# A change to a kernel

A Trainium2 kernel in Tile. Each change is traced through the code before it is run; then its result is given, and at the end why.

## The reference

~~~python
import jax, jax.numpy as jnp
from jax import lax
import numpy as np
D_MODEL = 1024
BATCH = 1
SEQ = 1024
DEPTH = 1
GM_WIDTH = D_MODEL
GM_GROUPS = 8
GM_GROUP_DIM = GM_WIDTH // GM_GROUPS
GM_CHUNK = 128
SSM_D_INNER = 2 * D_MODEL
SSM_HEAD_DIM = 64
SSM_HEADS = SSM_D_INNER // SSM_HEAD_DIM
SSM_GROUPS = 8
SSM_HEADS_PER_GROUP = SSM_HEADS // SSM_GROUPS
SSM_STATE = 128
SSM_CONV = 4
SSM_CHUNK = 128
SSM_CONV_DIM = SSM_D_INNER + 2 * SSM_GROUPS * SSM_STATE
N_BRANCH = 2
SPLITS = (
    GM_WIDTH,
    2 * GM_WIDTH,
    3 * GM_WIDTH,
    3 * GM_WIDTH + SSM_D_INNER,
    3 * GM_WIDTH + SSM_D_INNER + SSM_CONV_DIM,
    3 * GM_WIDTH + SSM_D_INNER + SSM_CONV_DIM + SSM_HEADS,
    3 * GM_WIDTH + SSM_D_INNER + SSM_CONV_DIM + SSM_HEADS + D_MODEL,
)
N_IN = 3 * GM_WIDTH + SSM_D_INNER + SSM_CONV_DIM + SSM_HEADS + N_BRANCH * D_MODEL
EPS = 1e-6
kernel_name = "hybrid_gmlp_ssd_gated_merge"
def rms_norm(x, w):
    xf = x.astype(jnp.float32)
    y = xf * lax.rsqrt(jnp.mean(xf * xf, axis=-1, keepdims=True) + EPS)
    return (y * w.astype(jnp.float32)).astype(x.dtype)
def layer_norm(x, w, b):
    xf = x.astype(jnp.float32)
    mu = jnp.mean(xf, axis=-1, keepdims=True)
    var = jnp.mean(jnp.square(xf - mu), axis=-1, keepdims=True)
    y = (xf - mu) * lax.rsqrt(var + EPS)
    return (y * w.astype(jnp.float32) + b.astype(jnp.float32)).astype(x.dtype)
def spatial_gating(u, v, ln_w, ln_b, w_s, b_s):
    b, s, _ = v.shape
    v = layer_norm(v, ln_w, ln_b)
    v = v.reshape(b, s // GM_CHUNK, GM_CHUNK, GM_GROUPS, GM_GROUP_DIM)
    mask = jnp.tril(jnp.ones((GM_CHUNK, GM_CHUNK), dtype=bool))
    w = jnp.where(mask[None], w_s, jnp.zeros_like(w_s))
    mixed = jnp.einsum('gts,bnsgd->bntgd', w, v) + b_s.T[None, None, :, :, None]
    return u * mixed.reshape(b, s, GM_WIDTH)
def causal_depthwise_conv(x, w, bias):
    k, ch = w.shape
    out = lax.conv_general_dilated(
        x, w[:, None, :], window_strides=(1,), padding=[(k - 1, 0)],
        dimension_numbers=('NWC', 'WIO', 'NWC'), feature_group_count=ch)
    return out + bias
def segsum_exp(a):
    t = a.shape[-1]
    cs = jnp.cumsum(a, axis=-1)
    diff = cs[..., :, None] - cs[..., None, :]
    mask = jnp.tril(jnp.ones((t, t), dtype=bool))
    return jnp.exp(jnp.where(mask, diff, -jnp.inf))
def ssd_scan(x, dt, a, bmat, cmat):
    b, s, h, p = x.shape
    q = SSM_CHUNK
    nc = s // q
    g, r, n = SSM_GROUPS, SSM_HEADS_PER_GROUP, SSM_STATE
    xd = (x * dt[..., None]).reshape(b, nc, q, g, r, p)
    adt = jnp.moveaxis((dt * a).astype(jnp.float32).reshape(b, nc, q, g, r), 2, -1)
    a_cs = jnp.cumsum(adt, axis=-1)
    bc = bmat.reshape(b, nc, q, g, n)
    cc = cmat.reshape(b, nc, q, g, n)
    decay = segsum_exp(adt)
    cb = jnp.einsum('bclgn,bcsgn->bcgls', cc, bc)
    y_diag = jnp.einsum('bcgls,bcgrls,bcsgrp->bclgrp', cb, decay, xd)
    decay_to_end = jnp.exp(a_cs[..., -1:] - a_cs)
    chunk_states = jnp.einsum('bcsgn,bcgrs,bcsgrp->bcgrpn', bc, decay_to_end, xd).astype(jnp.float32)
    chunk_decay = jnp.exp(a_cs[..., -1])
    def step(state, inp):
        cs, cd = inp
        return state * cd[..., None, None] + cs, state
    init = jnp.zeros((b, g, r, p, n), jnp.float32)
    _, prev_states = lax.scan(step, init, (jnp.moveaxis(chunk_states, 1, 0), jnp.moveaxis(chunk_decay, 1, 0)))
    prev_states = jnp.moveaxis(prev_states, 0, 1)
    y_off = jnp.einsum('bclgn,bcgrpn,bcgrl->bclgrp', cc, prev_states, jnp.exp(a_cs))
    return (y_diag + y_off).reshape(b, s, h, p).astype(x.dtype)
def hybrid_layer(x, c, ada_w, ada_b, norm_w, w_in, gm_ln_w, gm_ln_b, gm_ws, gm_bs,
                 conv_w, conv_b, dt_bias, a_log, d_skip, ssm_norm_w, w_proj_a, w_proj_b, w_out):
    b, s, _ = x.shape
    mod = jax.nn.silu(c) @ ada_w + ada_b
    shift, scale, gate = jnp.split(mod, 3, axis=-1)
    h = rms_norm(x, norm_w) * (1 + scale[:, None, :]) + shift[:, None, :]
    proj = h @ w_in
    gm_u, gm_v, gm_z, ssm_z, xbc, dt_raw, g_a, g_b = jnp.split(proj, SPLITS, axis=-1)
    y_a = spatial_gating(jax.nn.gelu(gm_u), jax.nn.gelu(gm_v), gm_ln_w, gm_ln_b, gm_ws, gm_bs) * jax.nn.silu(gm_z)
    xbc = jax.nn.silu(causal_depthwise_conv(xbc, conv_w, conv_b))
    xs, bm, cm = jnp.split(xbc, (SSM_D_INNER, SSM_D_INNER + SSM_GROUPS * SSM_STATE), axis=-1)
    dt = jax.nn.softplus((dt_raw + dt_bias).astype(jnp.float32))
    a = -jnp.exp(a_log.astype(jnp.float32))
    xh = xs.reshape(b, s, SSM_HEADS, SSM_HEAD_DIM)
    y_b = ssd_scan(xh, dt, a, bm.reshape(b, s, SSM_GROUPS, SSM_STATE), cm.reshape(b, s, SSM_GROUPS, SSM_STATE))
    y_b = y_b + xh * d_skip[:, None]
    yz = (y_b.reshape(b, s, SSM_D_INNER) * jax.nn.silu(ssm_z)).reshape(b, s, SSM_GROUPS, SSM_D_INNER // SSM_GROUPS)
    y_b = rms_norm(yz, ssm_norm_w.reshape(SSM_GROUPS, -1)).reshape(b, s, SSM_D_INNER)
    merged = jax.nn.sigmoid(g_a) * (y_a @ w_proj_a) + jax.nn.sigmoid(g_b) * (y_b @ w_proj_b)
    return x + gate[:, None, :] * (merged @ w_out)
def setup_inputs(seed: int = 0) -> dict:
    key = jax.random.key(seed)
    ks = jax.random.split(key, 24)
    nrm = jax.random.normal
    L, D = DEPTH, D_MODEL
    dt0 = jnp.exp(jax.random.uniform(ks[10], (L, SSM_HEADS), minval=np.log(1e-3), maxval=np.log(1e-1)))
    return {
        "x": nrm(ks[0], (BATCH, SEQ, D), jnp.float32),
        "c": nrm(ks[1], (BATCH, D), jnp.float32),
        "ada_w": nrm(ks[2], (L, D, 3 * D), jnp.float32) * D ** -0.5,
        "ada_b": 0.01 * nrm(ks[3], (L, 3 * D), jnp.float32),
        "norm_w": 1.0 + 0.1 * nrm(ks[4], (L, D), jnp.float32),
        "w_in": nrm(ks[5], (L, D, N_IN), jnp.float32) * D ** -0.5,
        "gm_ln_w": 1.0 + 0.1 * nrm(ks[6], (L, GM_WIDTH), jnp.float32),
        "gm_ln_b": 0.01 * nrm(ks[7], (L, GM_WIDTH), jnp.float32),
        "gm_ws": nrm(ks[8], (L, GM_GROUPS, GM_CHUNK, GM_CHUNK), jnp.float32) * GM_CHUNK ** -0.5,
        "gm_bs": 1.0 + 0.1 * nrm(ks[9], (L, GM_GROUPS, GM_CHUNK), jnp.float32),
        "conv_w": nrm(ks[11], (L, SSM_CONV, SSM_CONV_DIM), jnp.float32) * SSM_CONV ** -0.5,
        "conv_b": 0.01 * nrm(ks[12], (L, SSM_CONV_DIM), jnp.float32),
        "dt_bias": dt0 + jnp.log(-jnp.expm1(-dt0)),
        "a_log": jnp.log(jax.random.uniform(ks[13], (L, SSM_HEADS), minval=1.0, maxval=16.0)),
        "d_skip": 1.0 + 0.1 * nrm(ks[14], (L, SSM_HEADS), jnp.float32),
        "ssm_norm_w": 1.0 + 0.1 * nrm(ks[15], (L, SSM_D_INNER), jnp.float32),
        "w_proj_a": nrm(ks[16], (L, GM_WIDTH, D), jnp.float32) * GM_WIDTH ** -0.5,
        "w_proj_b": nrm(ks[17], (L, SSM_D_INNER, D), jnp.float32) * SSM_D_INNER ** -0.5,
        "w_out": nrm(ks[18], (L, D, D), jnp.float32) * D ** -0.5,
        "final_norm_w": 1.0 + 0.1 * nrm(ks[19], (D,), jnp.float32),
    }
def reference(x, c, ada_w, ada_b, norm_w, w_in, gm_ln_w, gm_ln_b, gm_ws, gm_bs, conv_w, conv_b,
              dt_bias, a_log, d_skip, ssm_norm_w, w_proj_a, w_proj_b, w_out, final_norm_w):
    for i in range(DEPTH):
        x = hybrid_layer(x, c, ada_w[i], ada_b[i], norm_w[i], w_in[i], gm_ln_w[i], gm_ln_b[i],
                         gm_ws[i], gm_bs[i], conv_w[i], conv_b[i], dt_bias[i], a_log[i], d_skip[i],
                         ssm_norm_w[i], w_proj_a[i], w_proj_b[i], w_out[i])
    return rms_norm(x, final_norm_w)
_drawn_inputs = setup_inputs
def setup_inputs(seed=0):
    import zlib
    import numpy as np
    out = dict(_drawn_inputs(seed))
    spreads = {}
    factors = {'ada_b': 5.493,
     'gm_ln_w': 3.422,
     'gm_ln_b': 39.527,
     'conv_b': 24.003,
     'd_skip': 20.294,
     'gm_bs': 2.72}
    for name, (base, spread) in spreads.items():
        noise = np.random.default_rng([zlib.crc32(name.encode()), seed]).standard_normal(out[name].shape)
        drawn = base * np.exp(spread * noise) if base else spread * noise
        out[name] = __import__('jax').numpy.asarray(drawn.astype(out[name].dtype))
    for name, factor in factors.items():
        out[name] = (out[name] * factor).astype(out[name].dtype)
    return out
~~~

## The kernel

This version passes the check below. Parts that the changes do not touch are left out, as marked.

~~~python
from contextlib import ExitStack
import concourse.bass as bass
import concourse.tile as tile
from concourse import mybir
from concourse._compat import with_exitstack
from concourse.masks import make_identity
F32 = mybir.dt.float32
F32R = mybir.dt.float32r
I32 = mybir.dt.int32
AF = mybir.ActivationFunctionType
ALU = mybir.AluOpType
PSUM = bass.MemoryType.PSUM
DRAM = bass.MemoryType.DRAM
P = 128
D = 1024
S = 1024
KT = D // P
NCH = S // P
NG = 8
HPG = 4
NH = 32
HD = 64
# ... lines 23 to 35 left out
):
    nc = tc.nc
    V, A, G, PE = nc.vector, nc.scalar, nc.gpsimd, nc.tensor
# ... lines 39 to 43 left out
    def dt_(shape, name):
        return dram.tile(shape, F32, name=name, tag=name)
    acs_d = dt_([NG, 4, HPG, 256], "acs_d")
    rs_d = [dt_([1, S], f"rs_d{g}") for g in range(NG)]
    ms_d = [dt_([1, S], f"ms_d{g}") for g in range(NG)]
    v_d = dt_([NG, P, NCH * P], "v_d")
    ya_d = [dt_([P, S], f"ya_d{g}") for g in range(NG)]
    mt_d = [dt_([P, S], f"mt_d{g}") for g in range(NG)]
    yb_d = [dt_([P, S], f"yb_d{n}") for n in range(2 * NG)]
    wo_d = [dt_([P, 7, 512], f"wo_d{k}") for k in range(4)]
    th_d = dt_([2 * D, S], "th_d")
    dt_d = dt_([P, 512], "dt_d")
    wb_d = [dram.tile([P, 5, 2, 512], F32, name=f"wb_d{k}", tag=f"wb_d{k}") for k in range(KT)]
    s_d = [dt_([P, 4, 6, 256], f"s_d{g}") for g in range(NG)]
    const = ctx.enter_context(tc.tile_pool(name="const", bufs=1))
    def cst(shape, name, dt=F32):
        return const.tile(shape, dt, name=name, tag=name)
    edge = ctx.enter_context(tc.tile_pool(name="edge", bufs=1, side="right"))
    def edg(shape, name):
        return edge.tile(shape, F32, name=name, tag=name)
    pin = tc.keep_in_program_order
    def mm(acc, l, r, first=True, last=True):
        pin(PE.matmul(acc, l, r, start=first, stop=last))
    def tp(dst, src, idn):
        pin(PE.transpose(dst, src, idn))
    def f32(t):
        return t.bitcast(F32)
    def load(dst, src):
        pin(nc.sync.dma_start(dst, src))
    def store(dst, src):
        nc.scalar.dma_start(dst, src)
    ident = cst([P, P], "ident")
    make_identity(nc, ident)
    ones = cst([P, P], "ones")
    G.memset(ones, 1.0)
    tri = cst([P, P], "tri")
    G.affine_select(out=tri, in_=ones, compare_op=ALU.is_ge, fill=0.0, base=0,
                    pattern=[[1, P]], channel_multiplier=-1)
    nhalf = cst([P, NCH], "nhalf")
    V.memset(nhalf, -0.5)
    def rsqrt(dst, v, tmp):
        V.tensor_scalar(dst.bitcast(I32), v.bitcast(I32), -0.5, float(0x5F3759DF),
                        op0=ALU.mult, op1=ALU.add)
        for _ in range(3):
            V.tensor_mul(tmp, dst, dst)
            V.scalar_tensor_tensor(tmp, tmp, -0.5, v, op0=ALU.mult, op1=ALU.mult)
            V.scalar_tensor_tensor(dst, tmp, 1.5, dst, op0=ALU.add, op1=ALU.mult)
    par = cst([P, P], "par")
    par2 = cst([P, P], "par2")
    cwt = cst([P, P], "cwt")
# ... lines 94 to 98 left out
    dthq = cst([P, NCH * NH], "dthq")
    dde = cst([P, NCH * NH], "dde")
    nacs = cst([P, NCH * NH], "nacs")
    cd = cst([P, NCH * NH], "cd")
    ssq = cst([P, NG * NCH + 24], "ssq")
    conv_wt = cwt.rearrange("p (k i) -> p k i", k=4)
# ... lines 105 to 112 left out
    for nm in BN:
        bop[nm] = [[hp.tile([P, 512], F32R, name=f"{nm}{v}{k}", tag=f"{nm}{v}{k}") for k in range(4)] for v in "hl"]
    KS = (0, 4, 1, 5, 2, 6, 3, 7)
# ... lines 116 to 119 left out
    def ax(name, tag="pm"):
        return psum0.tile([P, 512], F32, name=name, tag=tag, bufs=2 if tag == "px" else 1)
# ... lines 122 to 134 left out
    with tc.tile_pool(name="p0", bufs=1, reuse_waits="tile") as p0:
# ... lines 136 to 203 left out
        def matvec(n):
# ... lines 205 to 209 left out
            row = p0.tile([P, 256], F32, name=f"row{n}", tag="row", bufs=2)
            pin(A.copy(row, pm[:, 0:256]))
            mds[n] = row
        def modulation_product(n):
            pm, row = pms[n], mds[n]
# ... lines 215 to 223 left out
        def transposes(n, h):
            k = KS[n]
            px = pxs[n, h] if n + h == 0 else ax(f"px{n}_{h}", "px")
# ... lines 227 to 229 left out
        def rows_of_h(n, h):
            k, md, px = KS[n], mds[n], pxs[n, h]
# ... lines 232 to 318 left out
        for _ in range(6):
# ... lines 320 to 341 left out
        for _ in range(2):
# ... lines 343 to 348 left out
        for _ in start:
# ... lines 350 to 439 left out
                return psum.tile([P, 512], F32, name=name, tag="px", bufs=2)
# ... lines 441 to 443 left out
    def later(delay, f, *a):
        tasks.append((slot[0] + delay, f, a))
# ... lines 446 to 451 left out
    def wt(name, tag, bufs, dt=F32R):
# ... lines 453 to 455 left out
        for nm, col, k0 in (("11", c1, 0), ("21", c2, 0), ("22", c2, 4), ("12", c1, 4)):
# ... lines 457 to 476 left out
    def product(ps, l, bn, first=True):
# ... lines 478 to 484 left out
    def pair(name, ops, done1, done2, after=None, whole=False):
        keep = pin if name in first_c1 and not p2r else lambda i: i
        after = after or (lambda n: None)
# ... lines 488 to 490 left out
        def p2():
# ... lines 492 to 494 left out
        px = psum.tile([P, 512], F32, name=f"x{name}", tag="px", bufs=2)
# ... lines 496 to 499 left out
        py = bank(f"y{name}")
# ... lines 501 to 534 left out
        else:
            pending.append(p4)
# ... lines 537 to 539 left out
    bst = gx.tile([P, NCH, 2, 6], F32, name="bst", tag="bst")
    mv = gx.tile([P, NCH, 2], F32, name="mv", tag="mv")
    vr = gx.tile([P, 3, NCH], F32, name="vr", tag="vr")
    def dt_part1():
        dtt = wide("dtt2")
        load(dtt[:, 0:512], dt_d)
# ... lines 546 to 548 left out
    def dt_part1a(dtt, sm1, sm2):
        v3 = lambda t: t.rearrange("p (a b) -> p a b", a=NCH)
        bc = lambda t: t.unsqueeze(1).to_broadcast([P, NCH, NH])
        n = NCH * NH
# ... lines 553 to 556 left out
        id4 = ident.rearrange("p (h e c) -> p h e c", h=2, e=2)
# ... lines 558 to 562 left out
        V.scalar_tensor_tensor(e, dtr, -1.0, dtr, op0=ALU.mult, op1=ALU.max)
        A.activation(e, e, AF.Exp, scale=-1.0)
# ... lines 565 to 572 left out
    def dt_part1c(e, q, pl, dtr, dth, adt, ms):
        for m in ms:
            V.scalar_tensor_tensor(pl, pl, 1.0 / m, q, op0=ALU.add, op1=ALU.mult)
# ... lines 576 to 579 left out
    def dt_part1d(e, pl, dtr, dth, adt):
        v3 = lambda t: t.rearrange("p (a b) -> p a b", a=NCH)
        bc = lambda t: t.unsqueeze(1).to_broadcast([P, NCH, NH])
        V.scalar_tensor_tensor(pl, pl, 1.0, e, op0=ALU.add, op1=ALU.mult)
        V.tensor_scalar(dtr, dtr, 0.0, 0.5, op0=ALU.max, op1=ALU.mult)
# ... lines 585 to 587 left out
        V.tensor_mul(v3(adt), v3(dth), bc(abc))
        V.tensor_scalar_mul(dthq, dth, 2.0)
        later(8, dt_part2, dth, adt)
    def dt_part2(dth, adt):
        n = NCH * NH
        pa = bank("pacs")
        mm(pa[:, 0:n], tri, adt)
        mm(pa[:, n : 2 * n], ones, adt)
        V.tensor_scalar_mul(nacs, pa[:, 0:n], -1.0)
        A.activation(cd, pa[:, n : 2 * n], AF.Exp)
        V.tensor_add(dde, pa[:, n : 2 * n], nacs)
        A.activation(dde, dde, AF.Exp)
        V.tensor_mul(dde, dde, dthq)
        V.tensor_scalar_max(dthq, dthq, 1e-37)
        A.activation(dthq, dthq, AF.Ln)
        V.tensor_add(dthq, dthq, nacs)
        later(3, dt_part3)
    def dt_part3():
        act = wide("act")[0:NH, :]
        for q in range(2):
            pt = bank(f"pact{q}")
            for i in range(4):
                ch = q * 4 + i
                tp(pt[0:NH, i * P : (i + 1) * P], nacs[:, ch * NH : (ch + 1) * NH], ident)
            V.tensor_scalar_mul(act[:, q * 512 : (q + 1) * 512], pt[0:NH, :], -1.0)
        for g in range(NG):
            store(acs_d[g].rearrange("s h t -> h s t"),
                  act[HPG * g : HPG * (g + 1), :].rearrange("h (s t) -> h s t", s=4))
    def mix_weights():
        load(bsb, gm_bs.rearrange("g t -> (g t)").unsqueeze(0).to_broadcast([P, D]))
        wsn = wide("wsn").rearrange("p (g s) -> p g s", g=NG)
        load(wsn, gm_ws.rearrange("g t s -> t g s"))
        G.affine_select(out=wsn, in_=wsn, compare_op=ALU.is_ge, fill=0.0, base=0,
                        pattern=[[0, NG], [-1, P]], channel_multiplier=1)
        later(4, mix_weights2, wsn)
    def mix_weights2(wsn):
        nonlocal wst
        wst = gx.tile([P, NG, P], F32, name="wst", tag="wst")
        for q in range(2):
            pw = bank(f"pw{q}")
            for i in range(4):
                tp(pw[:, i * P : (i + 1) * P], wsn[:, q * 4 + i, :], ident)
            V.tensor_copy(wst[:, q * 4 : q * 4 + 4, :], pw.rearrange("p (a b) -> p a b", a=4))
        later(3, mix_weights3)
    def parts_of(src, name):
        hi, lo, one = wide(f"{name}h", F32R), wide(f"{name}l", F32R), wide(f"{name}1", F32R)[:, 0:P]
        V.tensor_copy(one, ones)
        A.copy(hi, src)
# ... lines 636 to 639 left out
    def mix_weights4(one, hi, lo):
        for q in range(2):
# ... lines 642 to 644 left out
            for i in range(4):
                g = q * 4 + i
                gs = slice(g * P, (g + 1) * P)
                V.scalar_tensor_tensor(bsb[:, gs], pr[:, i * P : (i + 1) * P], lnb[:, g : g + 1], bsb[:, gs],
                                       op0=ALU.mult, op1=ALU.add)
    gacc = [None]
    def gate_part(ks):
        if gacc[0] is None:
            gacc[0] = wide("gacc")
        for k in ks:
            w = wide(f"ag{k}")
            load(w, ada_w[k * P : (k + 1) * P, 2048:3072])
            if k == 0:
                V.tensor_scalar_mul(gacc[0], w, sc[:, k : k + 1])
            else:
                V.scalar_tensor_tensor(gacc[0], w, sc[:, k : k + 1], gacc[0], op0=ALU.mult, op1=ALU.add)
        if ks[-1] == KT - 1:
            gb = gm.tile([P, D], F32, name="gb", tag="bsb")
            load(gb, ada_b[:, 2048:3072].to_broadcast([P, D]))
# ... lines 664 to 666 left out
    def gate_part3(gb, one, hi, lo):
        for n in range(2):
            pg = bank(f"pg{n}")
            ns = slice(n * 512, (n + 1) * 512)
# ... lines 671 to 729 left out
    def v_block():
        V_OPS = (("p1", "b11", "x"), ("p5", "t1", "y"), ("p6", "t2", "x"), ("p3", "b22", "y"), ("p7", "t3", "x"),
# ... lines 732 to 810 left out
        for u, (nm, k) in enumerate(units):
            _, bn, pn = V_OPS[u // 4]
# ... lines 813 to 820 left out
            for i, n, j in at:
                (bh, bl), (wh, wl) = (bop[bn][v][units[i][1]] for v in range(2)), wops[i]
                l, r = ((bh, wh), (bl, wh), (bh, wl))[n]
                pin(PE.matmul(ps[pn][j], l[:, j * P : (j + 1) * P], r, start=nm in ("p1", "p5", "p2") and n + units[i][1] == 0,
                              stop=n == 2 and k == 3, skip_group_check=nm not in ("p1", "p5", "p2")))
            if u:
                wops.pop(u)
# ... lines 828 to 840 left out
    def v_stats():
        for ch in range(NCH):
# ... lines 843 to 845 left out
        V.scalar_tensor_tensor(vr[:, 2, :], mv[:, :, 0], -1.0, vr[:, 1, :], op0=ALU.mult, op1=ALU.mult)
    vns = {}
    def mix_load(g):
        vns[g] = vn = wide(f"vm{g}")
        load(vn, v_d[g])
        for ch in range(NCH):
            cs = slice(ch * P, (ch + 1) * P)
            A.activation(vn[:, cs], vn[:, cs], AF.Identity, scale=vr[:, 1, ch : ch + 1], bias=vr[:, 2, ch : ch + 1])
    def mix(g):
        vn = vns.pop(g)
        ya = wide(f"ya{g}")
        gs = slice(g * P, (g + 1) * P)
        for q in range(2):
            pm = bank(f"mix{g}_{q}")
# ... lines 860 to 862 left out
            V.scalar_tensor_tensor(
                ya[:, q * 512 : (q + 1) * 512].rearrange("p (a b) -> p a b", a=4),
                pm.rearrange("p (a b) -> p a b", a=4), lnw[:, g : g + 1],
                bsb[:, gs].unsqueeze(1).to_broadcast([P, 4, P]), op0=ALU.mult, op1=ALU.add)
# ... lines 867 to 872 left out
    def u_done(g):
        def done(cu):
            A.activation(cu, cu, AF.Gelu_apprx_tanh)
            V.tensor_mul(cu, cu, vns[g])
            store(ya_d[g], cu)
        return done
    def conv_done(i, g, r):
        def done(cc):
            ac = wide(f"ac{i}")
            A.activation(ac, cc, AF.Identity, scale=conv_wt[:, 3, i : i + 1], bias=conv_bt[:, i : i + 1])
            for s in (1, 2, 3):
                V.scalar_tensor_tensor(ac[:, s:], cc[:, : S - s], conv_wt[:, 3 - s, i : i + 1], ac[:, s:],
                                       op0=ALU.mult, op1=ALU.add)
            A.activation(ac, ac, AF.Silu)
            store(s_d[g][:, :, r, :], ac.rearrange("p (s t) -> p s t", s=4))
        return done
    def z_done(g, j):
        def done(cz):
            A.activation(cz, cz, AF.Silu)
            store(s_d[g][:, :, 4 + j, :], cz.rearrange("p (s t) -> p s t", s=4))
        return done
    def gate_done(i):
        def done(cg):
            A.activation(cg, cg, AF.Tanh, scale=0.5)
            store(th_d[i * P : (i + 1) * P, :], cg)
        return done
    def gcol(i):
        return (COL_GA if i < 8 else COL_GB) + (i % 8) * P
    jobs = []
    convs = []
    for g in range(NG):
        convs.append((f"cb{g}", COL_XBC + (24 + g) * P, COL_XBC + (16 + g) * P,
                      conv_done(24 + g, g, 0), conv_done(16 + g, g, 1), None))
        convs.append((f"x{g}", COL_XBC + 2 * g * P, COL_XBC + (2 * g + 1) * P,
                      conv_done(2 * g, g, 2), conv_done(2 * g + 1, g, 3), None))
    light = []
    for g in range(NG):
        light.append((f"z{g}", COL_Z + 2 * g * P, COL_Z + (2 * g + 1) * P, z_done(g, 0), z_done(g, 1), None))
    gpairs = []
    for i in range(2, 16, 2):
        gpairs.append((f"g{i}", gcol(i), gcol(i + 1), gate_done(i), gate_done(i + 1), None))
    for g in range(NG):
        jobs.append(convs.pop(0))
        jobs.append((f"uz{g}", COL_ZG + g * P, COL_U + g * P, zg_done(g), u_done(g), g))
    light = [p for q in zip(light, gpairs[:5] + [None] * 3) for p in q if p]
    while convs:
        jobs.append(convs.pop(0))
        for _ in range(1 if len(convs) in (1, 4, 7) else 2):
            jobs.append(light.pop(0))
    tail = gpairs[5:]
    def fac(t, g, s):
        return t.rearrange("p (c h) -> p c h", h=NH)[:, 2 * s : 2 * s + 2, HPG * g : HPG * (g + 1)]
# ... lines 925 to 927 left out
    def link(key, f):
        if key in last:
            with tc.issue_after(last[key]):
                i = f()
        else:
            i = f()
        last[key] = i.ins
        return i
    def beside_step():
        for w in work:
            if w[0] <= slot[0]:
                work.remove(w)
                w[1](*w[2:])
                return
    class Group:
        def __init__(self, g):
            self.g, self.pre, self.st, self.yz, self.y = g, {}, None, {}, {}
        def fetch(self, s):
            g, nm = self.g, f"{self.g}_{s}"
            n = nstep[0] % NSET
            nstep[0] += 1
            pool, b = (p2r, 2) if n < 2 else (p2q, NSET - 2)
            dcy = pool.tile([P, HPG, 2, P], F32, name=f"dcy{nm}", tag="dcy", bufs=b)
            load(dcy.rearrange("p h i l -> p (h i l)"),
                 acs_d[g, s].rearrange("h t -> (h t)").unsqueeze(0).to_broadcast([P, HPG * 256]))
            sl = pool.tile([P, 6, 256], F32, name=f"sl{nm}", tag="sl", bufs=b)
            load(sl, s_d[g][:, s])
            if n < 2:
                ea = p2r.tile([P, 2, 256], F32, name=f"ea{nm}", tag="ea", bufs=2)
            else:
                ea = turn(ea_r, f"ea{nm}", F32).rearrange("p (j t) -> p j t", j=2)
            self.pre[s] = (sl, dcy, ea)
        def mask(self, s):
            sl, dcy, ea = self.pre[s]
            for hh in range(2):
# ... lines 963 to 971 stand in the diff
                for h in range(HPG):
                    link("A", lambda: A.activation(dcy[:, h, i, :], dcy[:, h, i, :], AF.Exp,
                                                   bias=sub[:, i, h : h + 1]))
        def prep(self, s):
            g, nm = self.g, f"{self.g}_{s}"
            sl, dcy, ea = self.pre[s]
            px, pc = bank(f"px{nm}"), bank(f"pc{nm}")
            for i in range(2):
                tsl = slice(i * P, (i + 1) * P)
                mm(pc[:, i * P : (i + 1) * P], sl[:, 1, tsl], sl[:, 0, tsl])
                tp(pc[:, 256 + i * P : 256 + (i + 1) * P], sl[:, 1, tsl], ident)
                tp(px[:, i * 256 : i * 256 + P], sl[:, 2, tsl], ident)
                tp(px[:, i * 256 + P : i * 256 + 256], sl[:, 3, tsl], ident)
            x4 = px.rearrange("p (i h w) -> p i h w", i=2, h=HPG)
# ... lines 986 to 992 stand in the diff
            bn = p2x.tile([P, 256], F32, name=f"bn{nm}", tag="bn", bufs=3)
            link("A", lambda: A.copy(bn, pc[:, 256:512]))
            self.pre[s] = (sl, dcy, bn, xr, xe, ea)
        def front(self, s):
            g, nm = self.g, f"{self.g}_{s}"
            sl, dcy, bn, xd, xe, ea = self.pre[s]
            yi = bank(f"yi{nm}")
            for i in range(2):
                for h in range(HPG):
                    j, hh = h // 2, h % 2
                    mm(yi[hh * HD : (hh + 1) * HD, j * 256 + i * P : j * 256 + (i + 1) * P],
                       xd[:, i * 256 + h * HD : i * 256 + (h + 1) * HD], dcy[:, h, i, :])
            while posts:
                p, q, sq = posts.pop(0)
                p.post2(q, sq)
            sp = bank(f"sp{nm}")
            two = s < NCH // 2 - 1
            self.sts = [self.st]
            for i in range(2 if two else 1):
                mm(sp[:, i * 256 : (i + 1) * 256], bn[:, i * P : (i + 1) * P], xe[:, i * 256 : (i + 1) * 256])
# ... lines 1013 to 1016 left out
            for j in range(2):
                link("V", lambda: V.scalar_tensor_tensor(y1[:, j], sl[:, 2 + j], dskt[:, 2 * g + j : 2 * g + j + 1],
                                           yi[:, j * 256 : (j + 1) * 256], op0=ALU.mult, op1=ALU.add))
# ... lines 1020 to 1022 left out
        def mul_state(self, s, i):
            n = order.index((self.g, s))
            self.next = (st1[n % 2], st2[n % 3])[i]
            if self.st is not None:
                v3 = lambda t: t.rearrange("p (h w) -> p h w", h=HPG)
                link("G", lambda: G.tensor_mul(v3(self.next), v3(self.st),
                                 fac(cd, self.g, s)[:, i].unsqueeze(2).to_broadcast([P, HPG, HD])))
        def add_state(self, s, i, sp):
            if self.st is None:
                self.mul_state(s, i)
                link("V", lambda: V.tensor_copy(self.next, sp[:, 0:256]))
            else:
                link("V", lambda: V.tensor_add(self.next, self.next, sp[:, i * 256 : (i + 1) * 256]))
            self.st = self.next
            self.sts.append(self.st)
        def back(self, s):
            sl = self.pre[s][0]
            yn = bank(f"yn{self.g}_{s}")
            for i in range(2):
                if self.sts[i] is not None:
                    for j in range(2):
                        mm(yn[:, j * 256 + i * P : j * 256 + (i + 1) * P], self.sts[i][:, j * P : (j + 1) * P],
                           sl[:, 0, i * P : (i + 1) * P])
            self.evacuate(s, self.y.pop(s), yn)
            if s % 2:
                self.post(s // 2)
        def evacuate(self, s, y1, yn):
            g, nm = self.g, f"{self.g}_{s}"
            sl, ea = self.pre[s][0], self.pre[s][5]
            if s % 2 == 0:
                self.yz[s // 2] = p2r.tile([P, 2, 512], F32, name=f"yz{nm}", tag="w4", bufs=4)
            yz = self.yz[s // 2][:, :, (s % 2) * 256 : (s % 2 + 1) * 256]
            m = turn(ym_r, f"ym{nm}", F32).rearrange("p (j t) -> p j t", j=2)
            t0 = 0 if s else P
            link("V", lambda: V.tensor_tensor(m[:, :, t0:], yn.rearrange("p (j l) -> p j l", j=2)[:, :, t0:], ea[:, :, t0:],
                                op=ALU.mult))
            link("G", lambda: G.tensor_add(y1[:, :, t0:], y1[:, :, t0:], m[:, :, t0:]))
            link("G", lambda: G.tensor_mul(yz, y1, sl[:, 4:6]))
        def post(self, q):
            g = self.g
            for j in range(2):
                store(yb_d[2 * g + j][:, q * 512 : (q + 1) * 512], self.yz[q][:, j])
            yz = self.yz[q]
            if g < NG - 2 or q == 0:
                later(8, self.squares, q, [yz[:, j] for j in range(2)])
            else:
                later(3, self.late_squares)
        def late_squares(self):
            self.late = [turn(r, f"lq{self.g}{j}", F32) for j, r in enumerate((ym_r, y1_r))]
            for j in range(2):
                link("A", lambda: A.activation(self.late[j], self.yz[1][:, j], AF.Square))
            later(1, self.late_sum)
        def late_sum(self):
            link("G", lambda: G.tensor_add(self.late[0], self.late[0], self.late[1]))
        def squares(self, q, sq):
            for j in range(2):
                link("A", lambda: A.activation(sq[j], sq[j], AF.Square))
            work.append((slot[0] + 3, self.sum, q, sq))
        def sum(self, q, sq):
            link("G", lambda: G.tensor_add(sq[0], sq[0], sq[1]))
            later(2, posts.append, (self, q, sq[:1]))
# ... lines 1084 to 1090 stand in the diff
            with tc.high_priority():
                keep(V.tensor_scalar(row, pq[:, 0:P], 1.0 / 256, EPS, op0=ALU.mult, op1=ALU.add))
            keep((nc.gpsimd if late else nc.scalar).dma_start(ms_d[g][:, q * 512 : (q + 1) * 512].rearrange("o (i p) -> (o i) p", p=P),
                                     row[0:P:32, :]))
            if q == 1 and not late:
                later(3, self.post3)
        def columns(self):
            return ssq[:, self.g * NCH : (self.g + 1) * NCH]
        def post3(self):
            load(self.columns(), ms_d[self.g].rearrange("o (p c) -> (o p) c", p=P))
            if self.g < NG - 2:
                work.append((slot[0] + 3, self.root))
        def root(self):
            f = lambda: G.tensor_tensor(self.columns(), self.columns(), nhalf, op=ALU.pow)
            if self.g < NG - 2:
                link("G", f)
                later(3, self.post4)
            else:
                f()
        def post4(self):
            store(rs_d[self.g].rearrange("o (p c) -> (o p) c", p=P), self.columns())
    groups = [Group(g) for g in range(NG)]
    rows_bank = [bank]
    order = [(2 * r + j, s) for r in range(NG // 2) for s in range(4) for j in range(2)]
    done_f, done_m, done_d = [0], [0], [0]
    def fetch(n):
        while done_f[0] < min(n, len(order)):
            g, s = order[done_f[0]]
            groups[g].fetch(s)
            done_f[0] += 1
    def masks(n):
        while done_m[0] < min(n, len(order)):
            g, s = order[done_m[0]]
            groups[g].mask(s)
            done_m[0] += 1
    def decays(n):
        while done_d[0] < min(n, len(order)):
            g, s = order[done_d[0]]
            groups[g].decay(s)
            done_d[0] += 1
    def start_ssd():
        fetch(2)
        for n in range(2):
            later(3 + 5 * n, masks, n + 1)
            later(4 + 5 * n, decays, n + 1)
            g, s = order[n]
            later(13 + n, groups[g].prep, s)
    def stats():
        v_stats()
        mix_load(0)
    later(216, dt_part1)
    later(25, small_parameters)
    later(30, mix_weights)
    for k in range(KT):
        later(68 + 10 * k, gate_part, [k])
    yas, was, war, ya_raw, ya_tags = [], {}, {}, {}, {}
    room = [f"{nm}{v}{k}" for nm in BN for v in "hl" for k in range(4)]
    def take(name, tag=None, dt=F32R):
        return hp.tile([P, 512], dt, name=name, tag=tag or room.pop(0))
    def ring(n):
        return [room.pop(0) for _ in range(n)], [0]
# ... lines 1152 to 1155 left out
    def ya_load(k):
        ya_tags[k] = tags = [room.pop(0) for _ in range(4)]
        yh, yl = ([take(f"y{v}{k}{i}", tags[2 * n + i]) for i in range(2)] for n, v in enumerate("hl"))
        for i in range(2):
            load(f32(yl[i]), ya_d[k][:, i * 512 : (i + 1) * 512])
        ya_raw[k] = yh, yl
    def ya_operand(k):
        yh, yl = ya_raw[k]
        for i in range(2):
            pin(A.copy(yh[i], f32(yl[i])))
            pin(V.tensor_sub(yl[i], f32(yl[i]), f32(yh[i])))
        yas.append((yh, yl))
    war_r, wah_r, wal_r = [], [], []
    def wa_load(dd):
        war[dd] = []
        for i in range(2):
            wr = turn(war_r[0], f"wa{dd}_{i}", F32)
            load(wr.rearrange("p (k c) -> p k c", k=4),
                 w_proj_a[i * 512 : (i + 1) * 512, dd * P : (dd + 1) * P].rearrange("(k p) c -> p k c", p=P))
            war[dd].append(wr)
    def wa_block(dd):
        was[dd] = []
        for i, wr in enumerate(war.pop(dd)):
            wh, wl = turn(wah_r[0], f"wah{dd}_{i}"), turn(wal_r[0], f"wal{dd}_{i}")
            A.copy(wh, wr)
            was[dd].append((wh, wl, wr))
# ... lines 1182 to 1185 left out
    def beside(n):
# ... lines 1187 to 1189 left out
        elif n == 1:
            for r, c in ((war_r, 2), (wah_r, 2), (wal_r, 2)):
                r.append(ring(c))
            wa_load(0)
            more = [room.pop(0) for _ in range(2)]
# ... lines 1195 to 1208 left out
    pre = None
# ... lines 1210 to 1217 left out
    for n, (name, _, _, d1, d2, g) in enumerate(todo):
        if n == 0:
            later(5, stats)
        if n == NPRE:
            gxpool.__exit__(None, None, None)
            prepool = tc.tile_pool(name="prepool", bufs=1, side="right", reuse_waits="tile")
            pre = prepool.__enter__()
# ... lines 1225 to 1241 left out
        if n + 2 == len(todo):
            wspool.__exit__(None, None, None)
            p2xpool = tc.tile_pool(name="p2x", bufs=1, side="right", reuse_waits="tile")
            p2x = p2xpool.__enter__()
# ... lines 1246 to 1258 left out
    def proj_a():
        for dd in range(KT):
# ... lines 1261 to 1281 left out
            for h in range(2):
                keep(V.scalar_tensor_tensor(ths[h], ths[h], 1.0, pms[h], op0=ALU.add, op1=ALU.mult))
            for h in range(2):
                keep(nc.scalar.dma_start(mt_d[dd][:, h * 512 : (h + 1) * 512], ths[h]))
    for r in (war_r, wah_r, wal_r):
        r[0][0].extend(room.pop(0) for _ in range(2))
    tha_r, ea_r, y1_r, ym_r = (ring(c) for c in (4, 3, 2, 2))
    st_tag = room.pop(0)
    st = take("st", st_tag, F32)
    st1 = [st[:, 0:256], st[:, 256:512]]
    st2 = [pool.tile([P, 256], F32, name=f"st2{i}", tag=f"st{i}") for i, pool in enumerate((p2x, p2q, p2q))]
# ... lines 1293 to 1295 left out
    while tasks:
        run_tasks()
    pairs_done.append("")
# ... lines 1299 to 1305 left out
    fill = proj_a()
    left = [3 * KT * KT]
    def draw(n):
        for _ in range(n):
            left[0] -= next(fill, 1) is None
# ... lines 1311 to 1314 left out
    def ahead_of(n):
        with tc.high_priority():
            decays(n + 3)
            if n + 1 < len(order) and order[n + 1][1]:
                groups[order[n + 1][0]].mul_state(order[n + 1][1], 0)
            for _ in range(1 if n < 29 else 2):
                beside_step()
            masks(n + 4)
    def step(n, *fs):
        for f in fs:
            item(getattr(groups[order[n][0]], f), order[n][1])
    draw(6)
    for n in range(2):
        step(n, "front")
        ahead_of(n)
        draw(10)
    for n in range(len(order)):
        if n > 1:
            step(n, "front")
            ahead_of(n)
            draw(6 if n == 2 else 4 + n % 2)
        step(n, "back")
        if n == 1:
            draw(4)
        if n + 2 < len(order):
            step(n + 2, "prep")
        fetch(n + 6)
    while tasks or work or posts:
        draw(2)
        run_tasks()
        beside_step()
        while posts:
            p, q, sq = posts.pop(0)
            p.post2(q, sq)
    room.extend(ea_r[0] + [st_tag])
    room.extend(tag for k in range(KT - 2) for tag in ya_tags[k])
    def banks(name, c):
        return [psb.tile([P, 512], F32, name=f"{name}{j}", tag=f"b{c}{j}") for j in range(4)]
    big_r = [0]
    def big(name, dt=F32):
        pool, tag, b = ((p2r, "dcy", 2), (p2q, "dcy", 3), (p2q, "dcy", 3), (p2q, "dcy", 3), (p2r, "w4", 4),
                        (p2r, "w4", 4), (p2r, "dcy", 2), (p2r, "w4", 4), (p2r, "w4", 4))[big_r[0] % 9]
# ... lines 1357 to 1359 left out
    def slot_tile(name, dt=F32):
        tag = room.pop(0)
# ... lines 1362 to 1364 left out
    def give(name):
        room.append(tags_of.pop(name))
    n_gate = [0]
    def gate_slot(name):
        n_gate[0] += 1
        pool, tag, b = ((p2r, "ea", 2), (p2x, "xe", 3), (p2x, "xd", 3), (p2x, "xe", 3), (p2x, "xd", 3), (p2x, "xe", 3),
                        (p2x, "xd", 3), (p2r, "ea", 2))[n_gate[0] % 8]
# ... lines 1372 to 1374 left out
    rb_r, bh_r, bl_r = ((first[:n] + [rest.pop(0) for _ in range(c)], [0]) for n, c in ((3, 1), (0, 5), (0, 5)))
    room[:0] = war_r[0][0]
    yt, rbs = {}, {}
    def y_load(n, h):
        hs = slice(h * 512, (h + 1) * 512)
        if n % 2 == 0:
            rbs[n // 2, h] = rb = turn(rb_r, f"rb{n}_{h}", F32)
            load(rb, rs_d[n // 2][:, hs].to_broadcast([P, 512]))
        yt[n, h] = t = slot_tile(f"yn{n}_{h}")
        load(t, yb_d[n][:, hs])
    def y_norm(n, h):
        t = yt[n, h]
        f = lambda: V.scalar_tensor_tensor(t, t, snw[:, n : n + 1], rbs[n // 2, h], op0=ALU.mult, op1=ALU.mult)
        if n < 4 and h == 0:
            link("V", f)
        else:
            f()
    units = [(nm, k) for nm in ("p1", "p3", "p6", "p5", "p7", "p2", "p4") for k in range(KT)]
    aops, bops, raws = {}, {}, {}
    fresh = {"p1": (0, 0), "p3": (KT, 1), "p6": (0, 1), "p2": (KT, 0)}
    def loads(u):
        nm, k = units[u]
        if nm in fresh:
# ... lines 1398 to 1400 left out
        if nm in WB:
            load(f32(t), wb_d[k][:, WB[nm]])
# ... lines 1403 to 1407 left out
        nm, k = units[u]
        if nm in fresh:
# ... lines 1410 to 1427 left out
        if nm not in WB:
# ... lines 1429 to 1442 left out
        nm, k = units[u]
# ... lines 1444 to 1461 left out
            t = pool.tile([P, 3, 512], F32R, name=f"m{name}", tag="sl", bufs=b)
# ... lines 1463 to 1472 left out
    def split(nm, j, last=True):
# ... lines 1474 to 1485 left out
        V.scalar_tensor_tensor(dst, th, 1.0, acc, op0=ALU.add, op1=ALU.mult)
        V.tensor_add(dst, dst, ma)
        nm = (("a11", "a21"), ("a12", "a22"))[b // 4][h]
# ... lines 1489 to 1534 left out
    for tags, _ in (wah_r[0], wal_r[0], tha_r):
# ... lines 1536 to 1544 left out
    for u, (nm, k) in enumerate(units):
# ... lines 1546 to 1571 left out
        if nm in ("p7", "p2", "p4") and k % 2 == (nm != "p4"):
# ... lines 1573 to 1601 left out
        for _ in range(3):
# ... lines 1603 to 1606 left out
    def out_products(ps, nm, bn, j, t, cs, first):
        tsl = slice(t * P, (t + 1) * P)
# ... lines 1609 to 1647 left out
    for nm, bn, pn, first, t0, c, done in PRODUCTS:
# ... lines 1649 to 1731 left out
def kernel(**inputs):
# ... lines 1733 to 1739 left out
    for name in _INS:
        a = _np.ascontiguousarray(inputs[name])
        arrays[f"in_{name}_dram"] = a
        args.append(nc.dram_tensor(f"in_{name}_dram", a.shape, _mybir.dt.from_np(a.dtype), kind="ExternalInput").ap())
    for i, (shape, dtype) in enumerate(_OUTS):
        dt = _mybir.dt.from_np(_np.dtype(dtype))
        args.append(nc.dram_tensor(f"out_{i}_dram", shape, dt, kind="ExternalOutput").ap())
# ... lines 1747 to 1751 left out
~~~

## The check

Each version is built for the chip and then run in the instruction-level simulator with its race detector on. The run must end, and the outputs must be finite and agree with the reference within bounds. A version can fail by a data race, a semaphore race, a deadlock, NaN or inf, wrong values, a read of memory that it has not written, or a refusal by the build. The simulator fills memory that was never written with NaN and refuses most reads of bytes that still belong to an earlier tile. Tile gives a tile its slot at its first write; tiles of one tag take their slots in the order in which the code first writes them, while other ready work may be reordered; a deadlock over slots is found when the kernel is built.

## Change 1, to the kernel above

~~~diff
--- before.py
+++ after.py
@@ -963,9 +963,6 @@
                 link("A", lambda: A.activation(ea[hh * HD : (hh + 1) * HD],
                                                dcy.rearrange("p (j e) i l -> p e j (i l)", e=2)[hh * HD : (hh + 1) * HD, hh],
                                                AF.Exp))
-            d8 = dcy.rearrange("p h i l -> p (h i) l")
-            link("G", lambda: G.affine_select(out=d8, in_=d8, compare_op=ALU.is_ge, fill=-1e30, base=0,
-                                pattern=[[0, 2 * HPG], [1, P]], channel_multiplier=-1))
         def decay(self, s):
             dcy, sub = self.pre[s][1], fac(dthq, self.g, s)
             for i in range(2):
@@ -986,7 +983,10 @@
             xr = p2x.tile([P, 512], F32, name=f"xd{nm}", tag="xd", bufs=3)
             link("A", lambda: A.copy(xr, px))
             d3 = dcy.rearrange("p h i l -> p h (i l)")
-            link("V", lambda: V.tensor_tensor(d3, d3, pc[:, 0:256].unsqueeze(1).to_broadcast([P, HPG, 256]), op=ALU.mult))
+            p2 = pc[:, 0:256].rearrange("p (i l) -> p i l", i=2)
+            link("V", lambda: V.tensor_tensor(p2, p2, tri.unsqueeze(1).to_broadcast([P, 2, P]), op=ALU.mult))
+            link("V", lambda: V.scalar_tensor_tensor(d3, d3, 3e38, pc[:, 0:256].unsqueeze(1).to_broadcast([P, HPG, 256]),
+                                op0=ALU.min, op1=ALU.mult))
             xe = p2x.tile([P, 512], F32, name=f"xe{nm}", tag="xe", bufs=3)
             link("V", lambda: V.tensor_tensor(xe.rearrange("p (i h w) -> p i h w", i=2, h=HPG), x4,
                                 fac(dde, g, s).unsqueeze(3).to_broadcast([P, 2, HPG, HD]), op=ALU.mult))
@@ -1084,7 +1084,7 @@
         def post2(self, q, sq):
             g = self.g
             late = g >= NG - 2 and q
-            pq, row = rows_bank[0](f"pq{g}_{q}"), (cwt, tri)[g % 2]
+            pq, row = rows_bank[0](f"pq{g}_{q}"), (cwt, par)[g % 2]
             for i in range(4):
                 mm(pq[32 * i : 32 * i + 32, 0:P], ones[:, 0:32], sq[0][:, i * P : (i + 1) * P])
             keep = pin if late else lambda i: i
~~~

### Trace

1. The diff, hunk by hunk.
- `mask`: removes the GpSimd `affine_select` over `d8`, which filled every column l < partition s of `dcy` with -1e30. The two `ea` exponentials stay.
- `prep`: adds an in-place VectorE multiply of `pc[:, 0:256]` (PSUM) by `tri` broadcast over i = 0, 1. The `d3` product becomes min with 3e38, then multiply by `pc`.
- `post2`: `row` for odd g moves from `tri` to `par`, both [128,128] constants.

2. Does the new mask have the right orientation? `tri` comes from `pattern=[[1, P]], channel_multiplier=-1`, so it is 1 where l - p >= 0. The matmul `mm(pc[:, ...], sl[:, 1, tsl], sl[:, 0, tsl])` puts s (B) on partitions and l (C) on columns. The removed select used the same pattern and sign. At s = 0 every l stays; at s = 64, l = 64..127 stay; at s = 127 only l = 127 stays. The masks match.

3. Are the operands legal? The first product has one PSUM input (`pc`) and one SBUF input (`tri`), with fp32 output to PSUM. The second has `d3` in SBUF and `pc` in PSUM. The Trainium skill's PSUM page allows one PSUM tensor input per VectorE instruction and 4-byte writes. Shapes are [128,2,128] and [128,4,256], 256 and 1024 elements. Neither operand breaks a rule.

4. Can the in-place write race? PE writes `pc` by two matmuls and two transposes, VectorE rewrites columns 0:256, VectorE reads them, then ScalarE copies 256:512 to `bn`. All are accesses to one tile, so Tile orders them, including by bank between engines. The matmul groups have ended, and nothing accumulates onto the masked values. No race follows.

5. Does removing the GpSimd instruction lose an order? `ea` reads raw `dcy` on ScalarE. `decay` then overwrites `dcy[:, h, i, :]` on ScalarE, and tile tracking gives that write-after-read edge. The load of `dcy` still precedes both.

6. Who else uses `tri`? `dt_part2` reads it for `pacs`. The new reads run through all 32 `prep` calls, while `post2` of group 1 comes well before the last of them. Leaving `tri` as `row` would have destroyed the mask; the third hunk moves that write to `par`. `(cwt, par)[1]` covers g = 1, 3, 5, 7, so `tri` keeps its ones.

7. Does `par` hold something still live? It is declared beside `par2` and `cwt`; its fills and any views of it lie in left-out lines. No printed line reads `par` later. The deciding lines are left out, so no fault is established here.

8. What does `decay` now compute for l < s? `dcy` holds acs[l], and the bias `sub` comes from `dthq` = ln(2·dth) - acs[s]. The instruction is exp(acs[l] - acs[s] + ln dt[s]). With a negative, acs falls along the chunk, so for l < s the difference is positive. Formerly the argument was about -1e30 there and the result 0.

9. How large is it? `a_log` gives |a| from 1 to 16; `dt_bias` inverts dt0 from 0.001 to 0.1. `dt_raw` is a projection of normalized, modulated rows with spread somewhat above 1, so mean dt is about twice dt0. For dt0 = 0.05 and |a| = 12, one step is about 1.2, and over 127 steps (s = 127, l = 0) about 150. fp32 exp overflows above 88.7. Over 32 heads several such pairs are expected. At l = s - 1 the value stays small; at the far corner it is +inf.

10. Does the clamp contain it? In `prep`, min(inf, 3e38) = 3e38, then times masked `pc` = 0 gives 0. So `yi` gets a finite and correct triangle, and the outputs would be right. But the clamp comes after the ScalarE write: `A.activation(dcy[:, h, i, :], ..., AF.Exp, bias=...)` itself stores inf into SBUF, and `scalar_tensor_tensor` reads it. The Trainium skill gives Exp of +Inf as +Inf.

11. Weighing. Orientation, legality, order and the lifetime of `tri` close; `par` stays unseen. The infinity produced in `decay` arises on every schedule, before the clamp can act. The forecast is a stop on a non-finite intermediate. The doubt is whether intermediates are inspected at all: if only outputs are, the clamp and mask make this version correct.

Verdict before the run: it produces NaN or inf (chance of passing: 42 in 100).

### Result

The version produced NaN or inf.

~~~text
NonfiniteError: dt.float32@dcy0_0_7908_set+512:[[1024, 128], [1, 128]]_acted has 5331 nonfinite elements, 32.537841796875%
~~~

## Trying a fix

Steps 9 and 10 found it: `dcy0_0` has 5331 nonfinite of 16384 elements after the biased `AF.Exp` in `decay`, before `prep` clamps. The argument needs a bound first. Also, `par` may hold live columns; `cwt`, already overwritten by even groups, replaces it.

~~~diff
--- before.py
+++ after.py
@@ -968,6 +968,7 @@
             for i in range(2):
                 for h in range(HPG):
-                    link("A", lambda: A.activation(dcy[:, h, i, :], dcy[:, h, i, :], AF.Exp,
-                                                   bias=sub[:, i, h : h + 1]))
+                    link("V", lambda: V.tensor_scalar(dcy[:, h, i, :], dcy[:, h, i, :], sub[:, i, h : h + 1], 80.0,
+                                                      op0=ALU.add, op1=ALU.min))
+                    link("A", lambda: A.activation(dcy[:, h, i, :], dcy[:, h, i, :], AF.Exp))
         def prep(self, s):
             g, nm = self.g, f"{self.g}_{s}"
@@ -1085,5 +1086,5 @@
             g = self.g
             late = g >= NG - 2 and q
-            pq, row = rows_bank[0](f"pq{g}_{q}"), (cwt, par)[g % 2]
+            pq, row = rows_bank[0](f"pq{g}_{q}"), cwt
             for i in range(4):
                 mm(pq[32 * i : 32 * i + 32, 0:P], ones[:, 0:32], sq[0][:, i * P : (i + 1) * P])
~~~

Every argument is at most 80, so the exponential stays near 5.5e34 at most and the masked `pc` turns it into 0. Kept elements have arguments near ln dt or below, so the bound leaves them alone. No tile is added. The new VectorE links and the single `cwt` row add waits, all in program order, so a deadlock is unlikely. The remaining doubt is a pinned order in left-out lines. Chance of passing: 84 in 100.

The patched version passed the check.

The run confirms that bounding the exponent removes the overflow; the patched version was not run on a chip. The 16384 elements counted above are one [128, 128] block of `dcy0_0`, not the whole tile. By the code's arithmetic the later min and the masked `pc` already turned the infinity into 0, so the patch removes the intermediate that the check refuses and corrects no output. `decay` gains eight VectorE operations, each before its exponential, and odd and even groups now share `cwt`. The `ALU.min` with 3e38 in `prep` became redundant. That `par` holds live columns was a guess at left-out lines, and no run tested that hunk alone.

## Why change 1 failed

The deciding rule, taken from the message, is that an activation's result must itself be finite; a clamp in a later instruction comes too late. Before the change the `affine_select` in `mask` protected these lines, since its -1e30 made those exponentials 0.

By the code's arithmetic, min(inf, 3e38) times a `pc` masked to 0 is 0. An overflow to +Inf is then harmless to the outputs, and only the checker objects to it.

The trace in hindsight. Steps 8 to 10 decided it. Step 9 is low on size: it expects "several such pairs" over 32 heads, while the message counts 5331 in one block. A triangle of that size means overflow from a gap of about 25 positions, likely near 3.5 per step rather than 1.2. Its dt spread was a guess. The result settles step 11's doubt: intermediates are inspected. It does not settle step 7, the lifetime of `par`, which rested on left-out lines; the patched version no longer writes `par` in `post2`, so its pass does not settle that either.

To carry over. When a mask moves from before an exponential to after it, compute the largest exponent of the unmasked half. A later min and a multiply by zero can repair the value, but this check inspects the exponential's own result, so the argument must be bounded or masked before the exponential.
